# A change to a kernel

A Trainium2 kernel in Tile for eight cores. Each change is traced through the code before it is run; then its result is given, and at the end why.

## The inputs

From the reference program:

~~~python
D_MODEL = 2048
BATCH = 1
SEQ = 512
DEPTH = 1
NORM_EPS = 1e-6
N_BRANCH = 4
BRANCH_WIDTH = D_MODEL // 2
NUM_BUCKETS = 32
MAX_DISTANCE = 128
A_QK_DIM = 64
A_V_DIM = 2 * A_QK_DIM
A_HEADS = BRANCH_WIDTH // A_V_DIM
A_WIDTH = A_HEADS * A_V_DIM
Q_BLOCK = 128
B_HEAD_DIM = 64
B_HEADS = BRANCH_WIDTH // B_HEAD_DIM
B_KV_HEADS = B_HEADS // 4
B_WIDTH = B_HEADS * B_HEAD_DIM
WINDOW = 128
C_HEAD_DIM = 64
C_HEADS = BRANCH_WIDTH // C_HEAD_DIM
C_WIDTH = C_HEADS * C_HEAD_DIM
C_GROUPS = 2
C_STATE = 128
C_CONV = 4
CHUNK = 128
C_CONV_CH = C_WIDTH + 2 * C_GROUPS * C_STATE
D_WIDTH = BRANCH_WIDTH
D_CONV = 31
IN_SPLITS = (
    2 * A_HEADS * A_QK_DIM, 2 * A_HEADS * A_QK_DIM, A_WIDTH, A_WIDTH,
    B_WIDTH, B_KV_HEADS * B_HEAD_DIM, B_KV_HEADS * B_HEAD_DIM, B_WIDTH,
    C_CONV_CH, C_HEADS, C_WIDTH,
    2 * D_WIDTH, D_WIDTH,
    N_BRANCH * D_MODEL,
)
N_IN = sum(IN_SPLITS)
kernel_name = "hybrid_diffattn_swa_ssd_conformer"
_first_inputs = setup_float32
~~~

The reference program's inputs, by name, type and shape, before any split over the cores:

~~~text
x: bfloat16 [1, 512, 2048]
norm_w: bfloat16 [1, 2048]
w_in: bfloat16 [1, 2048, 20496]
diff_lambda: bfloat16 [1, 4, 64]
diff_subln_w: bfloat16 [1, 128]
swa_sinks: bfloat16 [1, 16]
ssd_conv_w: bfloat16 [1, 4, 1536]
ssd_conv_b: bfloat16 [1, 1536]
ssd_dt_bias: bfloat16 [1, 16]
ssd_a_log: bfloat16 [1, 16]
ssd_d: bfloat16 [1, 16]
ssd_norm_w: bfloat16 [1, 1024]
conf_conv_w: bfloat16 [1, 31, 1024]
conf_conv_b: bfloat16 [1, 1024]
conf_ln_w: bfloat16 [1, 1024]
conf_ln_b: bfloat16 [1, 1024]
w_branch: bfloat16 [1, 4, 1024, 2048]
w_out: bfloat16 [1, 2048, 2048]
rel_bias: bfloat16 [32, 24]
final_norm_w: bfloat16 [2048]
~~~

## The kernel

This version passes the check below.

~~~python
import math
import ml_dtypes
import numpy as np
import concourse.bass as bass
from concourse import mybir
from concourse.libnrt import ArmIdentity
from concourse.replica_groups import dma_engine_bitmask_d2d, get_dma_mask_from_physical
BF = mybir.dt.bfloat16
F32 = mybir.dt.float32
F16 = mybir.dt.float16
E = mybir.EngineType
ACT = mybir.ActivationFunctionType
OP = mybir.AluOpType
AX = mybir.AxisListType
NEG = -1.0e30
GROUPS = [list(range(8))]
ALL8 = ("core_a", "core_b", "hbm")
O_AQ, O_AK, O_AV, O_AG = 0, 1024, 2048, 3072
O_BQ, O_BK, O_BV, O_BG = 4096, 5120, 5376, 5632
O_CX, O_CB, O_CC, O_DT, O_CZ = 6656, 7680, 7936, 8192, 8208
O_DV, O_DGT, O_DG, O_MG = 9232, 10256, 11280, 12304
def input_shard_spec():
    return {
        "w_branch": (None, None, None, ALL8),
        "conf_conv_w": (None, None, ALL8),
        "conf_conv_b": (None, ALL8),
        "conf_ln_w": (None, ALL8),
        "conf_ln_b": (None, ALL8),
        "ssd_norm_w": (None, ALL8),
        "swa_sinks": (None, ALL8),
        "ssd_dt_bias": (None, ALL8),
        "ssd_a_log": (None, ALL8),
        "ssd_d": (None, ALL8),
    }
def _bucket(d):
    n = np.maximum(d, 0)
    nf = np.maximum(n, 1).astype(np.float32)
    large = 16 + (np.log(nf / np.float32(16)) / np.float32(math.log(8.0)) * np.float32(16)).astype(np.int32)
    large = np.minimum(large, 31)
    return np.where(n < 16, n, large)
def _onehot(dist, valid):
    m = np.zeros((33, dist.shape[0]), np.float32)
    b = _bucket(dist)
    for v in range(dist.shape[0]):
        m[b[v] if valid[v] else 32, v] = 1.0
    return m
def kernel(tc, ins, outs):
    nc = tc.nc
    bf = ml_dtypes.bfloat16
    ar = np.arange(128)
    eye = np.eye(128, dtype=np.float32)
    dA = 511 - np.arange(640)
    dB = 255 - np.arange(384)
    cb_np = np.concatenate([eye, eye[::-1], np.where(ar[None, :] < ar[:, None], NEG, 0.0), np.ones((128, 128))], axis=1)
    c_bf = nc.inline_tensor(cb_np.astype(bf), name="c_bf")
    c2_np = np.zeros((128, 1280), np.float32)
    c2_np[0:33, 0:1024] = np.concatenate([_onehot(dA, dA >= 0), _onehot(dB, (dB >= 0) & (dB < 128))], axis=1)
    c2_np[:, 1024:1152] = ar[:, None] <= ar[None, :]
    c2_np[:, 1152:1280] = ar[:, None] % 32 == ar[None, :] % 32
    c_2 = nc.inline_tensor(c2_np.astype(bf), name="c_2")
    selg = np.zeros((2, 8), np.float32)
    selg[0, :4] = 1.0
    selg[1, 4:] = 1.0
    c_sel = nc.inline_tensor(selg, name="c_sel")
    x, w_in = ins["x"], ins["w_in"]
    out = outs[0]
    pid = nc.sync.partition_id()
    gid = nc.gpsimd.partition_id()
    stt = nc.vector.scalar_tensor_tensor
    mm = nc.tensor.matmul
    from contextlib import ExitStack
    with ExitStack() as es:
        cst = es.enter_context(tc.sbuf_pool(name="cst", bufs=1))
        wp = es.enter_context(tc.sbuf_pool(name="wp", bufs=9))
        sb = es.enter_context(tc.sbuf_pool(name="sb", bufs=1))
        sb2 = es.enter_context(tc.sbuf_pool(name="sb2", bufs=2))
        pj = es.enter_context(tc.psum_pool(name="pj", bufs=2))
        pa = es.enter_context(tc.psum_pool(name="pa", bufs=1))
        px = es.enter_context(tc.psum_pool(name="px", bufs=4))
        dr = es.enter_context(tc.tile_pool(name="dr", bufs=1, space=bass.MemoryType.DRAM))
        xts = [sb.tile([128, 2048], BF, name="xt", tag="x4", bufs=4) for _ in range(4)]
        xv = x[0].rearrange("(t p) d -> p t d", p=128)
        for t in range(2):
            nc.sync.dma_start(out=xts[t][:], in_=xv[:, t, :])
        cbf = cst.tile([128, 512], BF, name="cbf")
        nc.scalar.dma_start(out=cbf[:], in_=c_bf[:, :])
        ident, jrev, mneg, ones_bf = cbf[:, 0:128], cbf[:, 128:256], cbf[:, 256:384], cbf[:, 384:512]
        nwr = cst.tile([16, 128], BF, name="nwr")
        nc.scalar.dma_start(out=nwr[:], in_=ins["norm_w"][0].rearrange("(k p) -> k p", p=128))
        wv = w_in[0].rearrange("(k p) n -> p k n", p=128)
        prow = cst.tile([46, 128], BF, name="prow")
        nc.gpsimd.memset(prow[:], 0.0)
        small = [(prow[0:31, :], ins["conf_conv_w"][0])]
        for off, r, n in ((pid * 64 + 1024, 1, 64), (pid * 128, 0, 128)):
            small.append((prow[34 + 4 * r:38 + 4 * r, 0:n], ins["ssd_conv_w"][0][:, bass.ds(off, n)]))
            small.append((prow[42 + r:43 + r, 0:n], ins["ssd_conv_b"][:, bass.ds(off, n)]))
        for r, nm in ((31, "conf_conv_b"), (32, "conf_ln_w"), (33, "conf_ln_b"), (44, "diff_subln_w"), (45, "ssd_norm_w")):
            small.append((prow[r:r + 1, :], ins[nm][:, :]))
        hs = cst.tile([128, 4, 2], BF, name="hs")
        for j, nm in ((1, "ssd_dt_bias"), (2, "ssd_a_log"), (0, "swa_sinks"), (3, "ssd_d")):
            small.append((hs[:, j, :], ins[nm][:, :].partition_broadcast(128)))
        tab = cst.tile([33, 3], BF, name="tab")
        small.append((tab[0:32, 0:1], ins["rel_bias"][:, bass.ds(pid, 1)]))
        small.append((tab[0:32, 1:3], ins["rel_bias"][:, bass.ds(pid * 2 + 8, 2)]))
        c2 = cst.tile([128, 1280], BF, name="c2")
        small.append((c2[:], c_2[:, :]))
        lamr = cst.tile([128, 4, 64], BF, name="lamr")
        small.append((lamr[:], ins["diff_lambda"][0].partition_broadcast(128)))
        sel = cst.tile([128, 8], F32, name="sel")
        small.append((sel[:], c_sel[bass.ds(pid // 4, 1), :].partition_broadcast(128)))
        def load(o, i, n=8, slip=True):
            step = o.shape[1] // n
            for h in range(n):
                nc.sync.dma_start(out=o[:, step * h:step * h + step], in_=i[:, step * h:step * h + step])
                if small and slip:
                    a, b = small.pop(0)
                    nc.sync.dma_start(out=a, in_=b)
        def load_w(col):
            w = wp.tile([128, 16, 128], BF, name="w", tag="w")
            load(w, wv[:, :, bass.ds(col, 128)], 4 if small else 8)
            return w
        def load_mg(b):
            if b < 2:
                w = wp.tile([128, 16, 256], BF, name="wq", tag="wq", bufs=2)
            else:
                w = cst.tile([128, 16, 256], BF, name="wq", tag="yall%d" % (b - 1))
            load(w, wv[:, :, bass.ds(pid * 256 + (O_MG + b * 2048), 256)], 4 if b == 0 else 8, b > 0)
            return w
        wMG = [load_mg(0)]
        for t in range(2, 4):
            nc.sync.dma_start(out=xts[t][:], in_=xv[:, t, :])
        wCM = wp.tile([128, 16, 128], BF, name="w", tag="w")
        load(wCM[:, :, 0:64], wv[:, :, bass.ds(pid * 64 + O_CB, 64)], 2)
        load(wCM[:, :, 64:128], wv[:, :, bass.ds(pid * 64 + O_BK, 64)], 2)
        wCX = load_w(pid * 128 + O_CX)
        wDV, wDG = load_w(pid * 128 + O_DV), load_w(pid * 128 + O_DGT)
        wtm = wp.tile([128, 16, 130], BF, name="wtm", bufs=1)
        nc.sync.dma_start(out=wtm[:, :, 0:2], in_=wv[:, :, bass.ds(pid * 2 + O_DT, 2)])
        load(wtm[:, :, 2:130], wv[:, :, bass.ds(pid * 128 + O_AV, 128)])
        wAQ, wAK, wAG = load_w(pid * 128 + O_AQ), load_w(pid * 128 + O_AK), load_w(pid * 128 + O_AG)
        wCZ = load_w(pid * 128 + O_CZ)
        wMG.append(load_mg(1))
        wBQ, wBG = load_w(pid * 128 + O_BQ), load_w(pid * 128 + O_BG)
        wMG.append(load_mg(2))
        wDg = load_w(pid * 128 + O_DG)
        wMG.append(load_mg(3))
        wb = []
        for b in range(4):
            w = wp.tile([128, 8, 256], BF, name="wb", tag="w")
            load(w, ins["w_branch"][0, b].rearrange("(k p) d -> p k d", p=128), 4)
            wb.append(w)
        wo = {}
        wov = ins["w_out"][0]
        nhalf = cst.tile([128, 1], F32, name="nhalf")
        nc.gpsimd.memset(nhalf[:], -0.5)
        one = cst.tile([128, 1], F32, name="one")
        nc.gpsimd.memset(one[:], 1.0)
        nw = cst.tile([128, 16], F32, name="nw")
        hT = [cst.tile([128, 8, 512], BF, name="hT%d" % i) for i in range(2)]
        gts = [cst.tile([128, 4, 512], F16, name="gts%d" % d) for d in range(2)]
        pg = [pj.tile([128, 512], F32, name="ps", tag="ps") for _ in range(2)]
        SP = 1792
        sst = [cst.tile([128, 4], F32, name="ss%d" % t) for t in range(4)]
        xns = []
        def sums(t):
            scr = sb2.tile([128, SP], BF, name="scr", bufs=1)
            scv = sb2.tile([128, 2048 - SP], BF, name="scv", bufs=1)
            nc.scalar.activation(scr[:], xts[t][:, 0:SP], ACT.Square, accum_out=sst[t][:, 0:1])
            stt(scv[:], xts[t][:, SP:2048], 1.0, xts[t][:, SP:2048], OP.mult, OP.mult, accum_out=sst[t][:, 1:2])
        def rstd(t):
            ss = sst[t]
            stt(ss[:, 2:3], ss[:, 0:1], 2048e-6, ss[:, 1:2], OP.add, OP.add)
            nc.gpsimd.tensor_tensor(ss[:, 3:4], ss[:, 2:3], nhalf[:], OP.pow)
        def norm(t):
            xn = sb2.tile([128, 2048], BF, name="xn", tag="xn")
            nc.vector.tensor_scalar(xn[:], xts[t][:], sst[t][:, 3:4], math.sqrt(2048.0), OP.mult, OP.mult)
            xns.append(xn)
        def flip(t, mid=lambda: None):
            ts = slice(t * 128, t * 128 + 128)
            for k0, n in ((0, 8), (8, 4), (12, 4)):
                if k0 == 8:
                    mid()
                pt = px.tile([128, 8, 128], BF, name="pt", tag="x")
                for k in range(n):
                    nc.tensor.transpose(pt[:, k, :], xns[t][:, (k0 + k) * 128:(k0 + k) * 128 + 128], ident)
                if k0 == 8:
                    for k in range(n):
                        nc.scalar.activation(hT[1][:, k, ts], pt[:, k, :], ACT.Copy, scale=nw[:, k0 + k:k0 + k + 1])
                else:
                    nc.vector.tensor_tensor(hT[k0 // 8][:, k0 % 8:k0 % 8 + n, ts], pt[:, 0:n, :], nw[:, k0:k0 + n].unsqueeze(2).to_broadcast([128, n, 128]), OP.mult)
        def mg0(t):
            for d in range(2):
                for k in range(16):
                    mm(pg[d][:, t * 128:t * 128 + 128], lhsT=wMG[0][:, k, d * 128:d * 128 + 128], rhs=hT[k // 8][:, k % 8, t * 128:t * 128 + 128],
                       start=(k == 0), stop=(k == 15))
        with tc.manual_schedule(engines={E.PE, E.DVE, E.Activation, E.Pool}):
            warm = cst.tile([128, 512], BF, name="warm", tag="yall0")
            nc.vector.memset(warm[:], 0.0)
            pw = px.tile([128, 512], F32, name="pw", tag="x")
            def keep_warm(n):
                for _ in range(n):
                    mm(pw[:], lhsT=warm[:, 0:128], rhs=warm[:], start=True, stop=True)
            keep_warm(11)
            sums(0)
            pn = px.tile([128, 16], BF, name="pn", tag="x")
            nc.tensor.transpose(pn[:], nwr[:], ident[0:16, 0:16])
            rstd(0)
            nc.vector.tensor_copy(nw[:], pn[:])
            keep_warm(5)
            sums(1)
            norm(0)
            rstd(1)
            flip(0)
            keep_warm(4)
            norm(1)
            mg0(0)
            flip(1)
            sums(2)
            rstd(2)
            mg0(1)
            sums(3)
            norm(2)
            rstd(3)
            flip(2)
            norm(3)
            keep_warm(3)
            flip(3)
            mg0(2)
            mg0(3)
        for d in range(2):
            nc.scalar.activation(gts[d][:, 0, :], pg[d][:], ACT.Tanh, scale=0.5)
        ohc = c2[0:33, 0:1024]
        nc.gpsimd.memset(tab[32:33, :], NEG)
        utri = cst.tile([128, 128], F32, name="utri")
        p2 = cst.tile([128, 128], F32, name="p2")
        ones_f = cst.tile([128, 128], F32, name="ones_f")
        nc.gpsimd.memset(ones_f[:], 1.0)
        pp = px.tile([128, 46], BF, name="pp", tag="x")
        nc.tensor.transpose(pp[:], prow[:], ident[0:46, 0:46])
        par = cst.tile([128, 46], F32, name="par")
        nc.vector.tensor_copy(par[:], pp[:])
        parh = cst.tile([128, 46], F32, name="parh")
        nc.vector.tensor_scalar(parh[:], par[:], 0.5, None, OP.mult)
        wA = cst.tile([128, 1], F32, name="wA")
        nc.vector.tensor_scalar(wA[:], par[:, 44:45], 0.5 * 0.8, None, OP.mult)
        hsf = cst.tile([128, 4, 2], F32, name="hsf")
        nsink = cst.tile([128, 2], F32, name="nsink")
        dskf = cst.tile([128, 1], F32, name="dskf")
        aneg = cst.tile([128, 2], F32, name="aneg")
        nlam = cst.tile([128, 1], F32, name="nlam")
        TA = cst.tile([128, 512], BF, name="TA")
        TB = cst.tile([128, 2, 256], BF, name="TB")
        def small2():
            nc.vector.tensor_copy(hsf[:], hs[:])
            nc.vector.tensor_scalar(nsink[:], hsf[:, 0, :], -1.0, None, OP.mult)
            for h in range(2):
                nc.vector.tensor_copy(dskf[64 * h:64 * h + 64, :], hsf[64 * h:64 * h + 64, 3, h:h + 1])
            nc.vector.tensor_copy(utri[:], c2[:, 1024:1152])
            nc.vector.tensor_copy(p2[:], c2[:, 1152:1280])
            nc.scalar.activation(aneg[:], hsf[:, 2, :], ACT.Exp)
            lp = cst.tile([128, 2, 64], F32, name="lp")
            lv = lamr[:].rearrange("p (a b) d -> p a b d", b=2)
            nc.vector.tensor_tensor(lp[:], lv[:, :, 0, :], lv[:, :, 1, :], OP.mult)
            ls = cst.tile([128, 2], F32, name="ls")
            nc.vector.tensor_reduce(ls[:], lp[:], axis=AX.X, op=OP.add)
            le = cst.tile([128, 2], F32, name="le")
            nc.scalar.activation(le[:], ls[:], ACT.Exp)
            stt(nlam[:], le[:, 1:2], -0.2, le[:, 0:1], OP.add, OP.subtract)
            gv = dr.tile([3, 1024], BF, name="gv")
            gsb = sb2.tile([3, 1024], BF, name="gsb", tag="xn")
            for j in range(2):
                pb = px.tile([3, 512], F32, name="pb", tag="x")
                mm(pb[:], lhsT=tab[:], rhs=ohc[:, j * 512:j * 512 + 512], start=True, stop=True)
                nc.scalar.copy(gsb[:, j * 512:j * 512 + 512], pb[:])
            nc.gpsimd.dma_start(out=gv[:], in_=gsb[:])
            def overlap(row, col, n):
                a = gv[row:row + 1, col:col + n]
                return bass.AP(a.tensor, a.offset, [[1, 128], [1, n]])
            nc.gpsimd.dma_start(out=TA[:], in_=overlap(0, 0, 512))
            for h in range(2):
                nc.gpsimd.dma_start(out=TB[:, h, :], in_=overlap(1 + h, 640, 256))
        done = set()
        bg = []
        def drain(n):
            for _ in range(min(n, len(bg))):
                bg.pop(0)()
        def ptile(name, w, evac):
            ps = pj.tile([128, 512], F32, name="ps", tag="ps")
            for k in range(16):
                mm(ps[:], lhsT=w[:, k, :], rhs=hT[k // 8][:, k % 8, :], start=(k == 0), stop=(k == 15))
                if k in (3, 7, 11):
                    drain(1)
                    yield
            evac(ps)
            done.add(name)
            drain(1)
            yield
        def run(g):
            for _ in g:
                pass
        def silu2(dst):
            def f(ps):
                t = sb2.tile([128, 512], F16, name="th", tag="th")
                nc.scalar.activation(t[:], ps[:], ACT.Tanh, scale=0.5)
                stt(dst[:], t[:], 1.0, ps[:], OP.add, OP.mult)
            return f
        def conv4(ps, P, wc, bcol, dst):
            pd = sb2.tile([128, 515], BF, name="pd", tag="pd")
            nc.gpsimd.memset(pd[:, 0:3], 0.0)
            nc.scalar.copy(pd[0:P, 3:515], ps[0:P, :])
            u = [sb2.tile([128, 512], F32, name="cu%d" % i, tag="f2", bufs=6) for i in range(2)]
            nc.vector.tensor_scalar(u[0][0:P], pd[0:P, 0:512], parh[0:P, wc:wc + 1], parh[0:P, bcol:bcol + 1], OP.mult, OP.add)
            for q in range(1, 4):
                stt(u[q % 2][0:P], pd[0:P, q:q + 512], parh[0:P, wc + q:wc + q + 1], u[(q + 1) % 2][0:P], OP.mult, OP.add)
            t = sb2.tile([128, 512], F16, name="th", tag="th")
            nc.scalar.activation(t[0:P], u[1][0:P], ACT.Tanh)
            stt(dst[0:P, :], t[0:P], 1.0, u[1][0:P], OP.add, OP.mult)
        cml = sb.tile([128, 512], BF, name="cml")
        cg = cst.tile([128, 8, 512], BF, name="cg", tag="yall3")
        bckv = sb.tile([128, 4, 512], BF, name="bckv", tag="x4", bufs=4)
        cBC, kvT = bckv[:, 0:2, :], bckv[:, 2:4, :]
        def allgather(dst, src):
            with tc.collective(replica_groups=GROUPS, shared_outs=[dst], sems=1) as cc:
                inc = cc.remote_dma_broadcast_einops(dst, src, remote_sem=cc.sems[0], repeat="R p f -> S p R f")
                cc.wait_inc(cc.sems[0], inc, acquire=[dst])
        def evCM(ps):
            nc.scalar.copy(cml[64:128, :], ps[64:128, :])
            conv4(ps, 64, 38, 43, cml)
            allgather(cg[:], cml[:])
            cgv = cg[:].rearrange("p (j r) f -> p j r f", j=2)
            for s in range(2):
                nc.gpsimd.dma_start(out=cBC[64 * s:64 * s + 64, :, :], in_=cgv[0:64, :, bass.ds(gid // 4 * 2 + s, 1), :].rearrange("p j r f -> p j (r f)"))
                nc.gpsimd.dma_start(out=kvT[64 * s:64 * s + 64, :, :], in_=cgv[64:128, :, bass.ds(gid // 2, 1), :].rearrange("p j r f -> p j (r f)"))
        cx = sb.tile([128, 512], BF, name="cx")
        run(ptile("CM", wCM, evCM))
        run(ptile("CX", wCX, lambda ps: conv4(ps, 128, 34, 42, cx)))
        dv = sb.tile([128, 512], BF, name="dv")
        hp = sb.tile([128, 30 + 512], BF, name="hp")
        dac2 = sb.tile([128, 2, 512], F32, name="dacc", tag="x4", bufs=4)
        dacc = [dac2[:, i, :] for i in range(2)]
        dc = dacc[0]
        def evDG(ps):
            tg = sb2.tile([128, 512], F16, name="th", tag="th")
            nc.scalar.activation(tg[:], ps[:], ACT.Tanh, scale=0.5)
            nc.gpsimd.memset(hp[:, 0:30], 0.0)
            stt(hp[:, 30:542], tg[:], 1.0, dv[:], OP.add, OP.mult)
            bg.append(lambda: nc.vector.tensor_scalar(dacc[0], hp[:, 0:512], parh[:, 0:1], par[:, 31:32], OP.mult, OP.add))
            for j in range(1, 31):
                bg.append(lambda j=j: stt(dacc[j % 2], hp[:, j:j + 512], parh[:, j:j + 1], dacc[(j + 1) % 2], OP.mult, OP.add))
        run(ptile("DV", wDV, lambda ps: nc.scalar.copy(dv[:], ps[:])))
        run(ptile("DG", wDG, evDG))
        small2()
        vA = sb.tile([128, 4, 128], BF, name="vA")
        vB = sb.tile([128, 4, 64], BF, name="vB")
        dtr = sb.tile([128, 4, 2], F32, name="dtr")
        for t in range(4):
            ps = pj.tile([128, 512], F32, name="ps", tag="ps")
            for k in range(16):
                mm(ps[:, 0:130], lhsT=hT[k // 8][:, k % 8, t * 128:t * 128 + 128], rhs=wtm[:, k, :], start=(k == 0), stop=(k == 15))
            nc.vector.tensor_tensor(dtr[:, t, :], ps[:, 0:2], hsf[:, 1, :], OP.add)
            nc.scalar.copy(vA[:, t, :], ps[:, 2:130])
            drain(2)
        dta = sb.tile([128, 4, 2], F32, name="dta")
        nc.vector.tensor_scalar(dta[:], dtr[:], -1.0, None, OP.mult)
        nc.vector.tensor_tensor(dta[:], dta[:], dtr[:], OP.min)
        nc.scalar.activation(dta[:], dta[:], ACT.Exp)
        nc.scalar.activation(dta[:], dta[:], ACT.Ln, bias=one[:, 0:1])
        dtt = sb.tile([128, 4, 2], F32, name="dtt")
        stt(dtt[:], dtr[:], 0.0, dta[:], OP.max, OP.add)
        da = sb.tile([128, 4, 2], F32, name="da")
        stt(da[:], dtt[:], -1.0, aneg[:].unsqueeze(1).to_broadcast([128, 4, 2]), OP.mult, OP.mult)
        s2z = sb.tile([128, 512], BF, name="s2z")
        s2a = sb.tile([128, 512], BF, name="s2a")
        s2b = sb.tile([128, 512], BF, name="s2b")
        s2d = sb.tile([128, 512], BF, name="s2d")
        yall = [cst.tile([128, 8, 512], BF, name="yall%d" % b) for b in range(3)]
        stat = sb.tile([128, 3, 4], F32, name="stat")
        statr = sb.tile([128, 8, 12], F32, name="statr")
        def colsum(js):
            p = px.tile([128, 3, 4], F32, name="cs", tag="x")
            for j, src in js:
                for t in range(4):
                    mm(p[:, j, t:t + 1], lhsT=src[:, t * 128:t * 128 + 128], rhs=ones_bf[:, 0:1], start=True, stop=True)
            lo, hi = js[0][0], js[-1][0] + 1
            nc.vector.tensor_copy(stat[:, lo:hi, :], p[:, lo:hi, :])
        ygs = sb.tile([128, 1024], F32, name="ygs", tag="x4", bufs=4)
        yg, sts = ygs[:, 0:512], ygs[:, 512:896].rearrange("p (c n) -> p c n", c=3)
        cB, cC = cBC[:, 0, :], cBC[:, 1, :]
        def mixC():
            pc = px.tile([128, 2, 8], F32, name="pc", tag="x")
            dav = da[:].rearrange("p c h -> p (c h)")
            mm(pc[:, 0, :], lhsT=utri, rhs=dav, start=True, stop=True)
            mm(pc[:, 1, :], lhsT=ones_f, rhs=dav, start=True, stop=True)
            acum = sb.tile([128, 4, 2], F32, name="acum")
            nc.vector.tensor_copy(acum[:].rearrange("p c h -> p (c h)"), pc[:, 0, :])
            dst = sb.tile([128, 4, 2], F32, name="dst")
            nc.vector.tensor_tensor(dst[:].rearrange("p c h -> p (c h)"), pc[:, 1, :], acum[:].rearrange("p c h -> p (c h)"), OP.subtract)
            nc.scalar.activation(dst[:], dst[:], ACT.Exp)
            px1 = px.tile([128, 4, 128], BF, name="px1", tag="x")
            for c in range(4):
                nc.tensor.transpose(px1[:, c, :], cx[:, c * 128:c * 128 + 128], ident)
            xdt = sb.tile([128, 4, 2, 64], BF, name="xdt")
            nc.vector.tensor_tensor(xdt[:].rearrange("p c h q -> p (c h) q"), px1[:].rearrange("p c (h q) -> p (c h) q", h=2),
                                    dtt[:].rearrange("p c h -> p (c h)").unsqueeze(2).to_broadcast([128, 8, 64]), OP.mult)
            xds = sb.tile([128, 4, 2, 64], BF, name="xds")
            nc.vector.tensor_tensor(xds[:].rearrange("p c h q -> p (c h) q"), xdt[:].rearrange("p c h q -> p (c h) q"),
                                    dst[:].rearrange("p c h -> p (c h)").unsqueeze(2).to_broadcast([128, 8, 64]), OP.mult)
            yield
            ea, mt, cme = [], [], []
            ea2 = sb.tile([128, 2, 512], F32, name="ea2", tag="x4", bufs=4)
            decs = []
            for h in range(2):
                pbc = px.tile([128, 4, 128], F32, name="pbc", tag="x")
                for c in range(4):
                    mm(pbc[:, c, :], lhsT=da[:, c, h:h + 1].to_broadcast([128, 128]), rhs=utri, start=True, stop=True)
                e = ea2[:, h, :]
                nc.scalar.activation(e, pbc[:].rearrange("p c l -> p (c l)"), ACT.Exp)
                ea.append(e)
                arg = sb2.tile([128, 4, 128], F32, name="arg", tag="f2", bufs=6)
                nc.vector.tensor_tensor(arg[:], pbc[:], acum[:, :, h:h + 1].to_broadcast([128, 4, 128]), OP.subtract)
                nc.gpsimd.tensor_tensor(arg[:], arg[:], mneg.unsqueeze(1).to_broadcast([128, 4, 128]), OP.add)
                dec = sb2.tile([128, 512], F32, name="dec", tag="f2", bufs=6)
                nc.scalar.activation(dec[:], arg[:].rearrange("p c l -> p (c l)"), ACT.Exp)
                decs.append(dec)
                yield
            pbt = px.tile([128, 4, 128], BF, name="pbt", tag="x")
            for c in range(3):
                nc.tensor.transpose(pbt[:, c, :], cB[:, c * 128:c * 128 + 128], ident)
            bT = sb.tile([128, 3, 128], BF, name="bT")
            nc.scalar.copy(bT[:], pbt[:, 0:3, :])
            pcb = px.tile([128, 512], F32, name="pcb", tag="x")
            for c in range(4):
                mm(pcb[:, c * 128:c * 128 + 128], lhsT=cB[:, c * 128:c * 128 + 128], rhs=cC[:, c * 128:c * 128 + 128], start=True, stop=True)
            for h in range(2):
                m = sb.tile([128, 512], BF, name="mt%d" % h)
                nc.vector.tensor_tensor(m[:], decs[h][:], pcb[:], OP.mult)
                mt.append(m)
                ce = sb.tile([128, 512], BF, name="cme%d" % h)
                nc.gpsimd.tensor_tensor(ce[:], ea[h], cC, OP.mult)
                cme.append(ce)
            yield
            pst = px.tile([128, 3, 128], F32, name="pst", tag="x")
            for c in range(3):
                mm(pst[:, c, :], lhsT=bT[:, c, :], rhs=xds[:, c].rearrange("p h q -> p (h q)"), start=True, stop=True)
            nc.scalar.copy(sts, pst[:])
            prev = sb.tile([128, 2, 128], F32, name="prev")
            prevb = sb.tile([128, 3, 128], BF, name="prevb")
            nc.scalar.copy(prevb[:, 0, :], sts[:, 0, :])
            for c in (1, 2):
                for h in range(2):
                    src = sts[:, 0, 64 * h:64 * h + 64] if c == 1 else prev[:, 0, 64 * h:64 * h + 64]
                    stt(prev[:, c - 1, 64 * h:64 * h + 64], src, ea[h][:, c * 128 + 127:c * 128 + 128], sts[:, c, 64 * h:64 * h + 64], OP.mult, OP.add)
                nc.scalar.copy(prevb[:, c, :], prev[:, c - 1, :])
            while "CZ" not in done:
                yield
            yield
            py = px.tile([128, 512], F32, name="py", tag="x")
            for c in range(4):
                for h in range(2):
                    o = py[64 * h:64 * h + 64, c * 128:c * 128 + 128]
                    mm(o, lhsT=xdt[:, c, h, :], rhs=mt[h][:, c * 128:c * 128 + 128], start=True, stop=(c == 0))
                    if c:
                        mm(o, lhsT=prevb[:, c - 1, 64 * h:64 * h + 64], rhs=cme[h][:, c * 128:c * 128 + 128], start=False, stop=True)
            yc0 = sb2.tile([128, 512], F32, name="yc0", tag="f2", bufs=6)
            stt(yc0[:], cx[:], dskf[:, 0:1], py[:], OP.mult, OP.add)
            stt(yg, yc0[:], 0.5, s2z[:], OP.mult, OP.mult)
            sq = sb2.tile([128, 512], BF, name="sq", tag="pd")
            nc.scalar.activation(sq[:], yg, ACT.Square)
            yield
            colsum([(0, sq)])
            while bg:
                yield
            dcb = sb.tile([128, 512], BF, name="dcb", tag="xds")
            nc.scalar.copy(dcb[:], dc)
            dsq = sb2.tile([128, 512], BF, name="sq", tag="pd")
            nc.scalar.activation(dsq[:], dc, ACT.Square)
            yield
            colsum([(1, dcb), (2, dsq)])
            with tc.collective(replica_groups=GROUPS, shared_outs=[statr[:]], sems=1) as cc:
                inc = cc.remote_dma_broadcast_einops(statr[:], stat[:].rearrange("p a f -> p (a f)"), remote_sem=cc.sems[0], repeat="R p f -> S p R f")
                cc.wait_inc(cc.sems[0], inc, acquire=[statr[:]])
            while "Dg" not in done:
                yield
            rsum = sb.tile([128, 3, 4], F32, name="rsum")
            tmpc = sb.tile([128, 8, 4], F32, name="tmpc")
            nc.vector.tensor_tensor(tmpc[:], statr[:, :, 0:4], sel[:].unsqueeze(2).to_broadcast([128, 8, 4]), OP.mult)
            nc.vector.tensor_reduce(rsum[:, 0, :], tmpc[:].rearrange("p r c -> p c r"), axis=AX.X, op=OP.add)
            nc.vector.tensor_reduce(rsum[:, 1:3, :].rearrange("p a c -> p (a c)"), statr[:, :, 4:12].rearrange("p r c -> p c r"), axis=AX.X, op=OP.add)
            mv = sb.tile([128, 4, 4], F32, name="mv")
            nc.vector.tensor_scalar(mv[:, 0, :], rsum[:, 0, :], 1.0 / 512, 1e-6, OP.mult, OP.add)
            nc.vector.tensor_scalar(mv[:, 2, :], rsum[:, 1, :], 1.0 / 1024, None, OP.mult)
            stt(mv[:, 3, :], mv[:, 2, :], -1.0, mv[:, 2, :], OP.mult, OP.mult)
            stt(mv[:, 1, :], rsum[:, 2, :], 1.0 / 1024, mv[:, 3, :], OP.mult, OP.add)
            nc.vector.tensor_scalar(mv[:, 1, :], mv[:, 1, :], 0.0, 1e-6, OP.max, OP.add)
            rv = sb.tile([128, 3, 4], F32, name="rv")
            nc.gpsimd.tensor_tensor(rv[:, 0:2, :], mv[:, 0:2, :], nhalf[:].unsqueeze(2).to_broadcast([128, 2, 4]), OP.pow)
            nc.vector.tensor_tensor(rv[:, 2, :], mv[:, 2, :], rv[:, 1, :], OP.mult)
            rvh = sb.tile([128, 2, 3, 4], BF, name="rvh")
            nc.vector.tensor_copy(rvh[:, 0], rv[:])
            nc.vector.tensor_tensor(rvh[:, 1], rv[:], rvh[:, 0], OP.subtract)
            yield
            def rowb(j):
                p = px.tile([128, 512], F32, name="gs", tag="x")
                for t in range(4):
                    for i in range(2):
                        mm(p[:, t * 128:t * 128 + 128], lhsT=rvh[:, i, j, t:t + 1].to_broadcast([128, 128]), rhs=ident, start=(i == 0), stop=(i == 1))
                return p
            pC = rowb(0)
            yc = sb2.tile([128, 512], BF, name="yc", tag="pd")
            stt(yc[:], yg, par[:, 45:46], pC[:], OP.mult, OP.mult)
            allgather(yall[2][:], yc[:])
            pD, pM = rowb(1), rowb(2)
            xd = sb2.tile([128, 512], F32, name="xd", tag="f2", bufs=6)
            nc.vector.tensor_tensor(xd[:], dc, pD[:], OP.mult)
            nc.vector.tensor_tensor(xd[:], xd[:], pM[:], OP.subtract)
            nc.vector.tensor_scalar(xd[:], xd[:], parh[:, 32:33], parh[:, 33:34], OP.mult, OP.add)
            td = sb2.tile([128, 512], F16, name="th", tag="th")
            nc.scalar.activation(td[:], xd[:], ACT.Tanh)
            sd = sb2.tile([128, 512], F32, name="sd", tag="f2", bufs=6)
            stt(sd[:], td[:], 1.0, xd[:], OP.add, OP.mult)
            yd = sb2.tile([128, 512], BF, name="yd", tag="pd")
            stt(yd[:], sd[:], 0.5, s2d[:], OP.mult, OP.mult)
            y3 = cst.tile([128, 8, 512], BF, name="y3", tag="yall3")
            yall.append(y3)
            allgather(y3[:], yd[:])
        qT = sb.tile([128, 512], BF, name="qT", tag="q")
        kT = sb.tile([128, 512], BF, name="kT", tag="k")
        ya = sb.tile([128, 512], BF, name="ya", tag="dv")
        def mixA():
            while not {"AQ", "AK"} <= done:
                yield
            for i in (3, 2, 1, 0):
                n = 128 * (i + 1)
                qs = slice(128 * i, 128 * i + 128)
                ps = pa.tile([128, 2, 512], F32, name="sc", tag="sc")
                for m in range(2):
                    mm(ps[:, m, 0:n], lhsT=qT[64 * m:64 * m + 64, qs], rhs=kT[64 * m:64 * m + 64, 0:n], start=True, stop=False)
                for m in range(2):
                    mm(ps[:, m, 0:n], lhsT=jrev, rhs=TA[:, 384 - 128 * i:512], start=False, stop=True)
                ngm = sb2.tile([128, 2], F32, name="ngm")
                nc.vector.tensor_reduce(ngm[:], ps[:, :, 0:n], axis=AX.X, op=OP.max, negate=True)
                P = sb2.tile([128, 2, 512], BF, name="P", tag="xn")
                sm = sb2.tile([128, 2], F32, name="sm")
                for m in range(2):
                    nc.scalar.activation(P[:, m, 0:n], ps[:, m, 0:n], ACT.Exp, bias=ngm[:, m:m + 1], accum_out=sm[:, m:m + 1])
                yield
                rr = sb2.tile([128, 2], F32, name="rr")
                nc.vector.reciprocal(rr[:], sm[:])
                nc.vector.tensor_tensor(rr[:, 1:2], rr[:, 1:2], nlam[:], OP.mult)
                a0 = sb2.tile([128, 512], BF, name="a0")
                nc.vector.tensor_scalar(a0[:, 0:n], P[:, 0, 0:n], rr[:, 0:1], None, OP.mult)
                aa = sb2.tile([128, 512], BF, name="aa")
                stt(aa[:, 0:n], P[:, 1, 0:n], rr[:, 1:2], a0[:, 0:n], OP.mult, OP.add)
                yield
                pat = px.tile([128, 4, 128], BF, name="pat", tag="x")
                for kt in range(i + 1):
                    nc.tensor.transpose(pat[:, kt, :], aa[:, kt * 128:kt * 128 + 128], ident)
                aT = sb2.tile([128, 4, 128], BF, name="aT", tag="aT")
                nc.scalar.copy(aT[:, 0:i + 1, :], pat[:, 0:i + 1, :])
                yield
                po = px.tile([128, 128], F32, name="po", tag="x")
                for kt in range(i + 1):
                    mm(po[:], lhsT=aT[:, kt, :], rhs=vA[:, kt, :], start=(kt == 0), stop=(kt == i))
                so = sb2.tile([128, 128], F32, name="so")
                s1 = sb2.tile([128, 2], F32, name="s1")
                nc.scalar.activation(so[:], po[:], ACT.Square, accum_out=s1[:, 0:1])
                nc.vector.tensor_scalar(s1[:, 1:2], s1[:, 0:1], 1.0 / 128, 1e-6, OP.mult, OP.add)
                rs = sb2.tile([128, 1], F32, name="rs")
                nc.gpsimd.tensor_tensor(rs[:], s1[:, 1:2], nhalf[:, 0:1], OP.pow)
                yo = sb2.tile([128, 128], BF, name="yo")
                nc.vector.tensor_scalar(yo[:], po[:], rs[:, 0:1], None, OP.mult)
                yield
                while "AG" not in done:
                    yield
                pyt = px.tile([128, 128], BF, name="pyt", tag="x")
                nc.tensor.transpose(pyt[:], yo[:], ident)
                stt(ya[:, qs], pyt[:], wA[:, 0:1], s2a[:, qs], OP.mult, OP.mult)
            allgather(yall[0][:], ya[:])
            done.add("A")
        qB = sb.tile([128, 512], BF, name="qB")
        yb = sb.tile([128, 512], BF, name="yb", tag="cml")
        kB = kvT[:, 0, :]
        def mixB():
            while "BQ" not in done:
                yield
            pv = px.tile([128, 4, 64], BF, name="pv", tag="x")
            for t in range(4):
                nc.tensor.transpose(pv[:, t, :], kvT[0:64, 1, t * 128:t * 128 + 128], ident[0:64, 0:64])
            nc.scalar.copy(vB[:], pv[:])
            for i in range(4):
                qs = slice(128 * i, 128 * i + 128)
                lo = max(0, i - 1) * 128
                n = 128 * (i + 1) - lo
                nb = n // 128
                ps = pa.tile([128, 2, 512], F32, name="scb", tag="sc")
                for h in range(2):
                    mm(ps[:, h, 0:n], lhsT=qB[64 * h:64 * h + 64, qs], rhs=kB[64 * h:64 * h + 64, lo:lo + n], start=True, stop=False)
                for h in range(2):
                    mm(ps[:, h, 0:n], lhsT=jrev, rhs=TB[:, h, 256 - n:256], start=False, stop=True)
                ngm = sb2.tile([128, 2], F32, name="ngmb")
                nc.vector.tensor_reduce(ngm[:], ps[:, :, 0:n], axis=AX.X, op=OP.max, negate=True)
                nc.vector.tensor_tensor(ngm[:], ngm[:], nsink[:], OP.min)
                P = sb2.tile([128, 2, 256], BF, name="PB", tag="PB")
                sm = sb2.tile([128, 2], F32, name="smb")
                for h in range(2):
                    nc.scalar.activation(P[:, h, 0:n], ps[:, h, 0:n], ACT.Exp, bias=ngm[:, h:h + 1], accum_out=sm[:, h:h + 1])
                sk = sb2.tile([128, 2], F32, name="sk")
                nc.vector.tensor_tensor(sk[:], ngm[:], nsink[:], OP.subtract)
                nc.scalar.activation(sk[:], sk[:], ACT.Exp)
                yield
                nc.vector.tensor_tensor(sm[:], sm[:], sk[:], OP.add)
                rr = sb2.tile([128, 2], F32, name="rrb")
                nc.vector.reciprocal(rr[:], sm[:])
                for h in range(2):
                    nc.vector.tensor_scalar(P[:, h, 0:n], P[:, h, 0:n], rr[:, h:h + 1], None, OP.mult)
                yield
                pbt2 = px.tile([128, 4, 128], BF, name="pbt2", tag="x")
                for h in range(2):
                    for kt in range(nb):
                        nc.tensor.transpose(pbt2[:, h * nb + kt, :], P[:, h, kt * 128:kt * 128 + 128], ident)
                pT = sb2.tile([128, 4, 128], BF, name="pT", tag="pT")
                nc.scalar.copy(pT[:, 0:2 * nb, :], pbt2[:, 0:2 * nb, :])
                yield
                while "BG" not in done:
                    yield
                pyb = px.tile([128, 128], F32, name="pyb", tag="x")
                for h in range(2):
                    for kt in range(nb):
                        mm(pyb[64 * h:64 * h + 64, :], lhsT=vB[:, lo // 128 + kt, :], rhs=pT[:, h * nb + kt, :], start=(kt == 0), stop=(kt == nb - 1))
                stt(yb[:, qs], pyb[:], 0.5, s2b[:, qs], OP.mult, OP.mult)
            allgather(yall[1][:], yb[:])
            done.add("B")
        def mg(b, d):
            return ptile("MG%d%d" % (b, d), wMG[b][:, :, d * 128:d * 128 + 128],
                         lambda ps: nc.scalar.activation(gts[d][:, b, :], ps[:], ACT.Tanh, scale=0.5))
        fill = [
            ptile("AQ", wAQ, lambda ps: nc.scalar.mul(qT[:], ps[:], 0.125)),
            ptile("AK", wAK, lambda ps: nc.scalar.copy(kT[:], ps[:])),
            ptile("CZ", wCZ, silu2(s2z)),
            ptile("AG", wAG, silu2(s2a)),
            ptile("BQ", wBQ, lambda ps: nc.scalar.mul(qB[:], ps[:], 0.125)),
            ptile("BG", wBG, silu2(s2b)),
            mg(1, 0), mg(1, 1),
            ptile("Dg", wDg, silu2(s2d)),
            mg(2, 0), mg(2, 1), mg(3, 0), mg(3, 1),
        ]
        mix = [mixC(), mixA(), mixB()]
        i = 0
        while fill or mix:
            for g in list(mix):
                try:
                    next(g)
                except StopIteration:
                    mix.remove(g)
            while fill:
                try:
                    next(fill[0])
                    break
                except StopIteration:
                    fill.pop(0)
            if not fill:
                drain(4)
        def load_wo(ks, pool, tag, **kw):
            w = pool.tile([128, len(ks), 2048], BF, name="wo", tag=tag, **kw)
            for j, k in enumerate(ks):
                r0 = (k % 8) * 256 + (k // 8) * 128
                load(w[:, j, :], wov[r0:r0 + 128, :], 4)
                wo[k] = w[:, j, :]
        for k in range(5):
            load_wo([k], wp, "w")
        for k in (5, 7):
            load_wo([k, k + 1], wp, "wq", bufs=2)
        for k in range(9, 13):
            load_wo([k], sb, "x4", bufs=4)
        load_wo([13, 14], cst, "hT0")
        load_wo([15], cst, "hT1")
        fnw = sb2.tile([128, 512], BF, name="fnw", tag="pT")
        xres = [sb2.tile([128, 512], BF, name="xres", tag="PB") for _ in range(2)]
        for q in range(4):
            qs, qc = slice(32 * q, 32 * q + 32), slice(512 * q, 512 * q + 512)
            nc.sync.dma_start(out=fnw[qs, :], in_=ins["final_norm_w"][qc].unsqueeze(0).partition_broadcast(32))
            for h in range(2):
                nc.sync.dma_start(out=xres[h][qs, :], in_=x[0][bass.ds(pid * 32 + h * 256, 32), qc])
        mr = [[sb.tile([128, 8, 32], BF, name="mr%d%d" % (h, d)) for d in range(2)] for h in range(2)]
        for h in range(2):
            hs2 = slice(256 * h, 256 * h + 256)
            acc = [sb2.tile([128, 256], F32, name="uacc%d" % d, tag="f2", bufs=6) for d in range(2)]
            for b, d in ((0, 0), (0, 1), (1, 0), (1, 1), (2, 0), (3, 0), (2, 1), (3, 1)):
                ps = pj.tile([128, 512], F32, name="ps", tag="ps")
                for k in range(8):
                    mm(ps[:, 0:256], lhsT=wb[b][:, k, d * 128:d * 128 + 128], rhs=yall[b][:, k, hs2], start=(k == 0), stop=(k == 7))
                if b == 0:
                    stt(acc[d][:], gts[d][:, b, hs2], 1.0, ps[:, 0:256], OP.add, OP.mult)
                    continue
                u = sb2.tile([128, 256], F32, name="u", tag="f2", bufs=6)
                stt(u[:], gts[d][:, b, hs2], 1.0, ps[:, 0:256], OP.add, OP.mult)
                if b < 3:
                    nc.vector.tensor_tensor(acc[d][:], acc[d][:], u[:], OP.add)
                    continue
                mgd = sb.tile([128, 256], BF, name="mg%d%d" % (h, d))
                nc.vector.tensor_tensor(mgd[:], acc[d][:], u[:], OP.add)
                with tc.collective(replica_groups=GROUPS, shared_outs=[mr[h][d][:]], sems=1) as cc:
                    inc = cc.remote_dma_broadcast_einops(mr[h][d][:], mgd[:].rearrange("p (s f) -> p s f", s=8), remote_sem=cc.sems[0], rearrange="R p S f -> S p R f")
                    cc.wait_inc(cc.sems[0], inc, acquire=[mr[h][d][:]])
        po2 = [px.tile([128, 512], F32, name="po2", tag="x") for _ in range(2)]
        falls = [cst.tile([128, 8, 512], BF, name="fall%d" % h, tag="yall%d" % h) for h in range(2)]
        fins = []
        def oproj(h, ks):
            for k in ks:
                for q in range(4):
                    mm(po2[h][32 * q:32 * q + 32, :], lhsT=mr[h][k // 8][:, k % 8, :], rhs=wo[k][:, 512 * q:512 * q + 512],
                       start=(k == 0), stop=(k == 15))
        def final(h):
            sr = sb2.tile([128, 1], F32, name="sr")
            res = sb2.tile([128, 512], F32, name="res", tag="f2", bufs=6)
            stt(res[:], po2[h][:], 0.5, xres[h][:], OP.mult, OP.add)
            rsq = sb2.tile([128, 512], BF, name="rsq", tag="xn")
            nc.scalar.activation(rsq[:], res[:], ACT.Square, accum_out=sr[:])
            rfw = sb2.tile([128, 512], F32, name="rfw", tag="f2", bufs=6)
            nc.vector.tensor_tensor(rfw[:], res[:], fnw[:], OP.mult)
            yield
            pf = px.tile([128, 1], F32, name="pf", tag="x")
            mm(pf[:], lhsT=p2[:], rhs=sr[:], start=True, stop=True)
            sf = sb2.tile([128, 2], F32, name="sf")
            nc.vector.tensor_scalar(sf[:, 0:1], pf[:], 1.0 / 2048, 1e-6, OP.mult, OP.add)
            nc.gpsimd.tensor_tensor(sf[:, 1:2], sf[:, 0:1], nhalf[:, 0:1], OP.pow)
            fin = sb2.tile([128, 512], BF, name="fin", tag="aT")
            nc.vector.tensor_scalar(fin[:], rfw[:], sf[:, 1:2], None, OP.mult)
            fins.append(fin)
            yield
        place = {}
        for k in range(128):
            a = ArmIdentity(k, n=128)
            place[a.logical] = a.pa
        oproj(0, range(16))
        f0, f1 = final(0), final(1)
        next(f0)
        oproj(1, range(8))
        next(f0)
        oproj(1, range(8, 16))
        next(f1)
        with tc.collective(replica_groups=GROUPS, shared_outs=[f[:] for f in falls], sems=2) as cc:
            for h in range(2):
                if h:
                    next(f1)
                for arm in tc.SwitchCoreId([E.Pool], n=128):
                    me = arm.logical % 8
                    dst = place[arm.logical - me]
                    masks = [get_dma_mask_from_physical(place[arm.logical - me + r].phys, dst.phys) for r in range(8)]
                    cc.remote_dma(falls[h][:, me, :], fins[h][:], remote_sem=cc.sems[h], pid=dst.pnc, routing_id=dst.rid, dma_engine_mask=masks[me])
                    if me == 0:
                        cc.wait_inc(cc.sems[h], sum(m.bit_count() for m in masks), acquire=[falls[h][:]])
        ov = out[0].rearrange("(h r t) (q f) -> h q t r f", h=2, t=32, q=4)
        with tc.If(pid == 0):
            for h in range(2):
                for q in range(4):
                    nc.sync.dma_start(out=ov[h, q], in_=falls[h][32 * q:32 * q + 32, :, :])
~~~

## The check

Each version is built for the chip and then run in the instruction-level simulator with its race detector on. The run must end, and the outputs must be finite and agree with the reference within bounds. A version can fail by a data race, a semaphore race, a deadlock, NaN or inf, wrong values, a read of memory that it has not written, or a refusal by the build. The simulator fills memory that was never written with NaN and refuses most reads of bytes that still belong to an earlier tile. Tile gives a tile its slot at its first write; tiles of one tag take their slots in the order in which the code first writes them, while other ready work may be reordered; a deadlock over slots is found when the kernel is built.

## Change 1, to the kernel above

~~~diff
--- before.py
+++ after.py
@@ -80,7 +80,7 @@
         dr = es.enter_context(tc.tile_pool(name="dr", bufs=1, space=bass.MemoryType.DRAM))
         xts = [sb.tile([128, 2048], BF, name="xt", tag="x4", bufs=4) for _ in range(4)]
         xv = x[0].rearrange("(t p) d -> p t d", p=128)
-        for t in range(2):
+        for t in range(3):
             nc.sync.dma_start(out=xts[t][:], in_=xv[:, t, :])
         cbf = cst.tile([128, 512], BF, name="cbf")
         nc.scalar.dma_start(out=cbf[:], in_=c_bf[:, :])
@@ -123,27 +123,23 @@
             if b < 2:
                 w = wp.tile([128, 16, 256], BF, name="wq", tag="wq", bufs=2)
             else:
-                w = cst.tile([128, 16, 256], BF, name="wq", tag="yall%d" % (b - 1))
+                w = cst.tile([128, 16, 256], BF, name="wq", tag="yall%d" % (b - 2))
             load(w, wv[:, :, bass.ds(pid * 256 + (O_MG + b * 2048), 256)], 4 if b == 0 else 8, b > 0)
             return w
         wMG = [load_mg(0)]
-        for t in range(2, 4):
-            nc.sync.dma_start(out=xts[t][:], in_=xv[:, t, :])
+        nc.sync.dma_start(out=xts[3][:], in_=xv[:, 3, :])
         wCM = wp.tile([128, 16, 128], BF, name="w", tag="w")
         load(wCM[:, :, 0:64], wv[:, :, bass.ds(pid * 64 + O_CB, 64)], 2)
         load(wCM[:, :, 64:128], wv[:, :, bass.ds(pid * 64 + O_BK, 64)], 2)
+        wDV, wDG = load_w(pid * 128 + O_DV), load_w(pid * 128 + O_DGT)
         wCX = load_w(pid * 128 + O_CX)
-        wDV, wDG = load_w(pid * 128 + O_DV), load_w(pid * 128 + O_DGT)
         wtm = wp.tile([128, 16, 130], BF, name="wtm", bufs=1)
         nc.sync.dma_start(out=wtm[:, :, 0:2], in_=wv[:, :, bass.ds(pid * 2 + O_DT, 2)])
         load(wtm[:, :, 2:130], wv[:, :, bass.ds(pid * 128 + O_AV, 128)])
-        wAQ, wAK, wAG = load_w(pid * 128 + O_AQ), load_w(pid * 128 + O_AK), load_w(pid * 128 + O_AG)
-        wCZ = load_w(pid * 128 + O_CZ)
-        wMG.append(load_mg(1))
+        wAQ, wAK = load_w(pid * 128 + O_AQ), load_w(pid * 128 + O_AK)
+        wCZ, wDg, wAG = load_w(pid * 128 + O_CZ), load_w(pid * 128 + O_DG), load_w(pid * 128 + O_AG)
         wBQ, wBG = load_w(pid * 128 + O_BQ), load_w(pid * 128 + O_BG)
-        wMG.append(load_mg(2))
-        wDg = load_w(pid * 128 + O_DG)
-        wMG.append(load_mg(3))
+        wMG += [load_mg(1), load_mg(2), load_mg(3)]
         wb = []
         for b in range(4):
             w = wp.tile([128, 8, 256], BF, name="wb", tag="w")
@@ -194,7 +190,7 @@
                     mm(pg[d][:, t * 128:t * 128 + 128], lhsT=wMG[0][:, k, d * 128:d * 128 + 128], rhs=hT[k // 8][:, k % 8, t * 128:t * 128 + 128],
                        start=(k == 0), stop=(k == 15))
         with tc.manual_schedule(engines={E.PE, E.DVE, E.Activation, E.Pool}):
-            warm = cst.tile([128, 512], BF, name="warm", tag="yall0")
+            warm = cst.tile([128, 512], BF, name="warm", tag="yall3")
             nc.vector.memset(warm[:], 0.0)
             pw = px.tile([128, 512], F32, name="pw", tag="x")
             def keep_warm(n):
@@ -210,22 +206,19 @@
             sums(1)
             norm(0)
             rstd(1)
-            flip(0)
-            keep_warm(4)
+            sums(2)
             norm(1)
+            flip(0, lambda: rstd(2))
+            norm(2)
+            keep_warm(3)
+            flip(1)
             mg0(0)
-            flip(1)
-            sums(2)
-            rstd(2)
+            sums(3)
+            flip(2, lambda: rstd(3))
             mg0(1)
-            sums(3)
-            norm(2)
-            rstd(3)
-            flip(2)
             norm(3)
-            keep_warm(3)
+            mg0(2)
             flip(3)
-            mg0(2)
             mg0(3)
         for d in range(2):
             nc.scalar.activation(gts[d][:, 0, :], pg[d][:], ACT.Tanh, scale=0.5)
@@ -289,11 +282,11 @@
             for k in range(16):
                 mm(ps[:], lhsT=w[:, k, :], rhs=hT[k // 8][:, k % 8, :], start=(k == 0), stop=(k == 15))
                 if k in (3, 7, 11):
-                    drain(1)
+                    drain(2)
                     yield
             evac(ps)
             done.add(name)
-            drain(1)
+            drain(2)
             yield
         def run(g):
             for _ in g:
@@ -333,7 +326,6 @@
                 nc.gpsimd.dma_start(out=kvT[64 * s:64 * s + 64, :, :], in_=cgv[64:128, :, bass.ds(gid // 2, 1), :].rearrange("p j r f -> p j (r f)"))
         cx = sb.tile([128, 512], BF, name="cx")
         run(ptile("CM", wCM, evCM))
-        run(ptile("CX", wCX, lambda ps: conv4(ps, 128, 34, 42, cx)))
         dv = sb.tile([128, 512], BF, name="dv")
         hp = sb.tile([128, 30 + 512], BF, name="hp")
         dac2 = sb.tile([128, 2, 512], F32, name="dacc", tag="x4", bufs=4)
@@ -349,6 +341,7 @@
                 bg.append(lambda j=j: stt(dacc[j % 2], hp[:, j:j + 512], parh[:, j:j + 1], dacc[(j + 1) % 2], OP.mult, OP.add))
         run(ptile("DV", wDV, lambda ps: nc.scalar.copy(dv[:], ps[:])))
         run(ptile("DG", wDG, evDG))
+        run(ptile("CX", wCX, lambda ps: conv4(ps, 128, 34, 42, cx)))
         small2()
         vA = sb.tile([128, 4, 128], BF, name="vA")
         vB = sb.tile([128, 4, 64], BF, name="vB")
@@ -479,8 +472,6 @@
             with tc.collective(replica_groups=GROUPS, shared_outs=[statr[:]], sems=1) as cc:
                 inc = cc.remote_dma_broadcast_einops(statr[:], stat[:].rearrange("p a f -> p (a f)"), remote_sem=cc.sems[0], repeat="R p f -> S p R f")
                 cc.wait_inc(cc.sems[0], inc, acquire=[statr[:]])
-            while "Dg" not in done:
-                yield
             rsum = sb.tile([128, 3, 4], F32, name="rsum")
             tmpc = sb.tile([128, 8, 4], F32, name="tmpc")
             nc.vector.tensor_tensor(tmpc[:], statr[:, :, 0:4], sel[:].unsqueeze(2).to_broadcast([128, 8, 4]), OP.mult)
@@ -518,11 +509,13 @@
             nc.scalar.activation(td[:], xd[:], ACT.Tanh)
             sd = sb2.tile([128, 512], F32, name="sd", tag="f2", bufs=6)
             stt(sd[:], td[:], 1.0, xd[:], OP.add, OP.mult)
+            while "Dg" not in done:
+                yield
             yd = sb2.tile([128, 512], BF, name="yd", tag="pd")
             stt(yd[:], sd[:], 0.5, s2d[:], OP.mult, OP.mult)
-            y3 = cst.tile([128, 8, 512], BF, name="y3", tag="yall3")
-            yall.append(y3)
             allgather(y3[:], yd[:])
+        y3 = cst.tile([128, 8, 512], BF, name="y3", tag="yall3")
+        yall.append(y3)
         qT = sb.tile([128, 512], BF, name="qT", tag="q")
         kT = sb.tile([128, 512], BF, name="kT", tag="k")
         ya = sb.tile([128, 512], BF, name="ya", tag="dv")
@@ -637,11 +630,11 @@
             ptile("AQ", wAQ, lambda ps: nc.scalar.mul(qT[:], ps[:], 0.125)),
             ptile("AK", wAK, lambda ps: nc.scalar.copy(kT[:], ps[:])),
             ptile("CZ", wCZ, silu2(s2z)),
+            ptile("Dg", wDg, silu2(s2d)),
             ptile("AG", wAG, silu2(s2a)),
             ptile("BQ", wBQ, lambda ps: nc.scalar.mul(qB[:], ps[:], 0.125)),
             ptile("BG", wBG, silu2(s2b)),
             mg(1, 0), mg(1, 1),
-            ptile("Dg", wDg, silu2(s2d)),
             mg(2, 0), mg(2, 1), mg(3, 0), mg(3, 1),
         ]
         mix = [mixC(), mixA(), mixB()]
@@ -685,16 +678,16 @@
         for h in range(2):
             hs2 = slice(256 * h, 256 * h + 256)
             acc = [sb2.tile([128, 256], F32, name="uacc%d" % d, tag="f2", bufs=6) for d in range(2)]
-            for b, d in ((0, 0), (0, 1), (1, 0), (1, 1), (2, 0), (3, 0), (2, 1), (3, 1)):
+            for b, d in ((2, 0), (2, 1), (3, 0), (3, 1), (0, 0), (1, 0), (0, 1), (1, 1)):
                 ps = pj.tile([128, 512], F32, name="ps", tag="ps")
                 for k in range(8):
                     mm(ps[:, 0:256], lhsT=wb[b][:, k, d * 128:d * 128 + 128], rhs=yall[b][:, k, hs2], start=(k == 0), stop=(k == 7))
-                if b == 0:
+                if b == 2:
                     stt(acc[d][:], gts[d][:, b, hs2], 1.0, ps[:, 0:256], OP.add, OP.mult)
                     continue
                 u = sb2.tile([128, 256], F32, name="u", tag="f2", bufs=6)
                 stt(u[:], gts[d][:, b, hs2], 1.0, ps[:, 0:256], OP.add, OP.mult)
-                if b < 3:
+                if b != 1:
                     nc.vector.tensor_tensor(acc[d][:], acc[d][:], u[:], OP.add)
                     continue
                 mgd = sb.tile([128, 256], BF, name="mg%d%d" % (h, d))
@@ -703,7 +696,7 @@
                     inc = cc.remote_dma_broadcast_einops(mr[h][d][:], mgd[:].rearrange("p (s f) -> p s f", s=8), remote_sem=cc.sems[0], rearrange="R p S f -> S p R f")
                     cc.wait_inc(cc.sems[0], inc, acquire=[mr[h][d][:]])
         po2 = [px.tile([128, 512], F32, name="po2", tag="x") for _ in range(2)]
-        falls = [cst.tile([128, 8, 512], BF, name="fall%d" % h, tag="yall%d" % h) for h in range(2)]
+        falls = [cst.tile([128, 8, 512], BF, name="fall%d" % h, tag="yall%d" % (h + 2)) for h in range(2)]
         fins = []
         def oproj(h, ks):
             for k in ks:
~~~

### Trace

1. Hunks in order.
 - x loads: `range(3)`, with `xts[3]` after `load_mg(0)`; tag x4.
 - `load_mg`: b=2,3 move from tags yall1/yall2 to yall0/yall1.
 - Weight loads reordered: wDV, wDG before wCX; wDg before wAG; `load_mg(1..3)` last. Tags w (9 slots) and wq, sync queue, `small` pops.
 - `warm` goes from tag yall0 to yall3.
 - Prologue reorder: sums, norm, flip, mg0, keep_warm; tags xn, x, scr, scv; banks pg.
 - `drain(1)` becomes `drain(2)`, twice.
 - CX runs after DG; tags pd, th, f2, x4.
 - The Dg wait moves below `sd`; the `y3` tile and its append move out of mixC.
 - Dg moves up in `fill`.
 - Up-projection branch order, with new `b == 2` and `b != 1` tests.
 - `falls` move to yall2/yall3.

2. Small loads. The list holds 1+4+5+4+2+1+1+1 = 19 entries. wMG[0] passes `b > 0` = False, so no pop. wCM pops 4, wDV 4, wDG 4, wCX 4, leaving 3; `load(wtm[:, :, 2:130], ...)` takes 8 steps and pops those 3. All of prow, hs, tab, c2, lamr and sel are therefore issued before any reader in the code, and Tile draws the waits.

3. Tag w, 9 slots. First writes: wCM, wDV, wDG, wCX, wAQ, wAK, wCZ, wDg, wAG fill nine. wBQ needs a release (wCM's), wBG wDV's, wb0..3 those of wDG, wCX, wAQ, wAK, and wo0..4 the rest. Could the sync queue block something that it must itself feed? wBQ and wBG wait only for CM and DV, whose weights and small inputs precede them on the queue. MG1..3 follow and have free slots. wb2 waits on AQ, loaded earlier. No edge points back up the queue.

4. Prologue slots. xn has 2 buffers: norm(0), norm(1), flip(0), norm(2), flip(1), flip(2), norm(3), flip(3). norm(2) needs the slot read by flip(0), which precedes it; norm(3) needs that of flip(1), also earlier. `xns` appends in order 0..3, so `xns[t]` exists at each flip: flip(2) follows norm(2).

5. Prologue order under `manual_schedule`. DVE: sums 0, rstd 0, nw copy, sums 1, norm 0, rstd 1, sums 2, norm 1, first evacuation of flip(0), then `mid()`, which is rstd(2). That reads `ss[:, 0:1]` and `ss[:, 1:2]`, written by sums(2) before flip(0). norm(2) waits on Pool's pow for t=2, issued inside flip(0). For t=3, sums(3) precedes `flip(2, lambda: rstd(3))`, and norm(3) follows. Activation: sums 0, 1, 2, then the middle evacuations of flips 0 and 1, sums 3, the rest. No engine waits on a later entry of its own list through another.

6. PSUM tag x, 4 slots. pw stays live until the last `keep_warm(3)` before flip(1). During flip(0): pw plus three pt tiles, with pn already freed by `tensor_copy(nw[:], pn[:])`. That is exactly four. flip(1) then takes slots from flip(0)'s evacuations and pw; all precede it on their engines.

7. mg0. mg0(0) follows flip(0), mg0(1) flip(1), mg0(2) flip(2), mg0(3) flip(3). Each `start=(k == 0)` clears bits of the whole bank, but groups in one bank run one after another and each is finished before the next begins; the Trainium skill's PSUM page says that only bits, not data, are cleared.

8. cst tags. yall0: wMG[2], yall[0]. yall1: wMG[3], yall[1]. yall2: yall[2], fall0. yall3: warm, cg, y3, fall1. Every full tile is 8 KiB per partition (16·256·2 = 8·512·2), so no growth. warm's last read precedes cg's allgather in evCM; cg's readers are the four gpsimd copies in evCM, before y3.

9. Is y3 bound when mixC uses it? The tile and `yall.append(y3)` run before `mix = [mixC(), ...]`, so the closure resolves and index 3 is y3. Its slot comes only at the allgather's write, after cg's.

10. Interleave by hand: each ptile takes 4 rounds. AQ 1–4, AK 5–8, CZ 9–12, Dg 13–16, AG 17–20, BQ 21–24, BG 25–28, MG10 29–32, MG11 33–36, MG20 37–40. mixC sees CZ at round 13, py at 14, colsum 0 at 15, colsum 1,2 and the stat collective at 16, rowb at 17. At 17 Dg is done, added at the end of round 16, so s2d is written before `stt(yd[:], ...)`.

11. bg: 31 entries. The end of DG drains 2, CX 8, the vA loop 8, AQ 8, AK the last 5. So `while bg` is clear at 15, and dc is `dacc[30 % 2]` = `dacc[0]`. Steps append and pop in order, so the ping-pong holds.

12. Slot cycle on yall0? mixA starts at 9, waits for AG until 21, and reaches `allgather(yall[0][:], ya[:])` at 33, before MG20 is traced. That write needs wMG[2] released, after MG21. Does MG20 or MG21 need anything behind that collective? Their operands are wMG[2] and hT, their banks come from pj and are freed by Activation's tanh into gts. No Pool instruction and no yall[0] reader is among these, so other ready work proceeds. yall[1] (round 38) waits on wMG[3] after MG31, likewise independent. Neither closes a loop.

13. Tag th, 2 buffers. Order is CM, DG, CX, CZ, Dg, td, AG, BG. AG's tanh must come after td's first write, and td needs statr. statr depends on stat and the px tiles of round 16 and earlier, none on AG: mixA's earlier px tiles are consumed by round 12, and pyt comes later. A stall is possible, a cycle is not. pd keeps sq, dsq, yc, yd; f2 keeps yc0, xd, sd with predecessors freed.

14. Tag x4: xt0..3, then bckv, dacc, ea2, ygs and wo9..12, 4 KiB each. Fine.

15. Collectives. All cores trace the same order: cg, stat, yall[2], y3, yall[0], yall[1]. Each source precedes its send; Pool work of mixA only waits for symmetric sends.

16. Up-projection. For each d the order is 2, 3, 0, 1: b=2 creates acc, 3 and 0 add, 1 builds mgd and sends. Every branch counts once. Two acc and the u tiles fit f2's six. `falls` wait for the readers of yall[2] and y3, all earlier in code, and are named in `shared_outs`, with `acquire` on the receiver. The handshake inside the collective is not printed.

17. Weighing. No race, uninitialised read or lost operand appeared. The riskiest new access is the yall[0] gather into the slot of wMG[2], traced before MG20; it is closed by the MG evacuation `nc.scalar.activation(gts[d][:, b, :], ps[:], ACT.Tanh, scale=0.5)`, which needs nothing of it. Should the forecast be wrong, a slot deadlock there is the likeliest failure. The forecast is a pass.

Verdict before the run: it passes the check (chance of passing: 87 in 100).

### Result

The version passed the check.

## Why change 1 passed

A near version deadlocked:

~~~text
concourse.bass_interp.DeadlockException: Deadlock detected!
Tile w_239 (needed by I-240, InstDMACopy from kernel.py::114) is waiting for a slot of tag 'w' (without tag= or offset=, a tile's tag is its name) of pool 'wp' (bufs=9); all of that tag's slots are held by w_145, w_154, w_163, w_172, w_194, w_203, w_212, w_221, w_230.
If the tiles on a line above must be live at the same time, raise bufs= for their tag or give some of them another tag.
Core 0, ins I-241, InstDMACopy from kernel.py::114 deadlocked waiting for instruction I-240, InstDMACopy from kernel.py::114 to start in instruction I-241
[cut]
~~~

From that version to this one:

~~~diff
--- before.py
+++ after.py
@@ -191,5 +191,5 @@
                        start=(k == 0), stop=(k == 15))
         with tc.manual_schedule(engines={E.PE, E.DVE, E.Activation, E.Pool}):
-            warm = cst.tile([128, 512], BF, name="warm", tag="yall0")
+            warm = cst.tile([128, 512], BF, name="warm", tag="yall3")
             nc.vector.memset(warm[:], 0.0)
             pw = px.tile([128, 512], F32, name="pw", tag="x")
~~~

The place where the change could most easily have broken is tag `yall0`. `load_mg` now uses `tag="yall%d" % (b - 2)`, so wMG[2]'s load is the first write of `yall0`, and in the code it stands before `nc.vector.memset(warm[:], 0.0)`. The line that keeps this right is `name="warm", tag="yall3"`: there warm is written first, and cg and y3 come after.

In the near version warm still had `tag="yall0"`. Its memset would then need wMG[2] written, read by MG20 and MG21 and released. That load stands behind wBQ's on the sync queue. The message shows a tenth tile of tag `w`, `w_239` (wBQ, the tenth in code order), waiting while nine hold every slot. The first of them is released only by CM's matmuls, which read hT. On PE and DVE, hT's production stands behind `keep_warm(11)` and the memset. So the load waits for CM, CM for hT, hT for warm, and warm for a load queued behind the first one.

The rule is Tile's, stated with the check: tiles of one tag take slots in code order of first write. The message shows the `w` slot and the DMA waits; the link through warm is read from the code.

On a chip. No chip run of this version is shown, and a pass in the simulator leaves that open.

The trace in hindsight. The forecast was right, but the trace did not name the real hazard. Step 8 comes nearest: its "yall3: warm, cg, y3, fall1" and "yall0: wMG[2], yall[0]" give the right orders, yet it checks only warm's release, not what warm would wait for under `yall0`. Step 3's "No edge points back up the queue" holds only with warm off `yall0` and `yall1`, and the step does not say so. Step 5's DVE list leaves out warm's memset, which heads it and is where the near version stuck. Recounted: 19 small entries, 31 bg entries, 8 KiB tiles, rounds 13 to 17, 33 and 38 all agree. The pass settles the slot doubts of steps 12 and 13. Step 12 leans on other ready work proceeding; step 15 assumes symmetric sends; step 16 names an unprinted handshake.

To carry over. When a tile's pool tag is renamed, list every tile of the old and new tags in code order of first write. Check that a tile needed early, such as a warm-up operand under a fixed schedule, does not come after one whose load or readers depend on that early work.
